# A change to a kernel

A Trainium2 kernel in Tile for eight cores. Each change is traced through the code before it is run; then its result is given, and at the end why.

## The inputs

From the reference program:

~~~python
D_MODEL = 1024
BATCH = 1
SEQ = 1024
DEPTH = 1
ATTN_HEADS = 8
ATTN_KV_HEADS = 2
ATTN_HEAD_DIM = 64
ATTN_GROUP = ATTN_HEADS // ATTN_KV_HEADS
WINDOW = 128
ATTN_BLOCK = WINDOW
ATTN_Q_WIDTH = ATTN_HEADS * ATTN_HEAD_DIM
ATTN_KV_WIDTH = ATTN_KV_HEADS * ATTN_HEAD_DIM
MLSTM_HEADS = 4
MLSTM_QK_DIM = 64
MLSTM_V_DIM = 128
MLSTM_QK_WIDTH = MLSTM_HEADS * MLSTM_QK_DIM
MLSTM_V_WIDTH = MLSTM_HEADS * MLSTM_V_DIM
MLSTM_CHUNK = 128
CONV_WIDTH = 4
D_FF = -(-(8 * D_MODEL) // (3 * 256)) * 256
NORM_EPS = 1e-6
SPLIT_SIZES = (ATTN_Q_WIDTH, ATTN_KV_WIDTH, ATTN_KV_WIDTH,
               2 * MLSTM_QK_WIDTH, MLSTM_V_WIDTH,
               MLSTM_V_WIDTH, MLSTM_HEADS, MLSTM_HEADS,
               D_MODEL, D_MODEL)
IN_WIDTH = sum(SPLIT_SIZES)
kernel_name = "hybrid_swa_sink_alibi_mlstm_gated_swiglu"
_drawn_inputs = setup_float32
def setup_float32(seed: int = 0) -> dict:
    key = jax.random.key(0)
    ks = jax.random.split(key, 20)
    f32 = jnp.float32
    def nrm(k, shape, scale):
        return jax.random.normal(k, shape, f32) * scale
    return {
        "x": nrm(ks[0], (BATCH, SEQ, D_MODEL), 1.0),
        "norm1_g": 1.0 + nrm(ks[1], (DEPTH, D_MODEL), 0.02),
        "w_in": nrm(ks[2], (DEPTH, D_MODEL, IN_WIDTH), D_MODEL ** -0.5),
        "conv_w": nrm(ks[3], (DEPTH, CONV_WIDTH, 2 * MLSTM_QK_WIDTH), CONV_WIDTH ** -0.5),
        "conv_b": nrm(ks[4], (DEPTH, 2 * MLSTM_QK_WIDTH), 0.01),
        "i_bias": nrm(ks[5], (DEPTH, MLSTM_HEADS), 0.1),
        "f_bias": jnp.linspace(3.0, 6.0, MLSTM_HEADS, dtype=f32)[None, :] + nrm(ks[6], (DEPTH, MLSTM_HEADS), 0.1),
        "mlstm_norm_g": 1.0 + nrm(ks[7], (DEPTH, MLSTM_V_WIDTH), 0.02),
        "attn_sinks": nrm(ks[8], (DEPTH, ATTN_HEADS), 0.5),
        "w_attn_branch": nrm(ks[9], (DEPTH, ATTN_Q_WIDTH, D_MODEL), ATTN_Q_WIDTH ** -0.5),
        "w_mlstm_branch": nrm(ks[10], (DEPTH, MLSTM_V_WIDTH, D_MODEL), MLSTM_V_WIDTH ** -0.5),
        "w_out": nrm(ks[11], (DEPTH, D_MODEL, D_MODEL), D_MODEL ** -0.5),
        "norm2_g": 1.0 + nrm(ks[12], (DEPTH, D_MODEL), 0.02),
        "w_ffn_gate": nrm(ks[13], (DEPTH, D_MODEL, D_FF), D_MODEL ** -0.5),
        "w_ffn_up": nrm(ks[14], (DEPTH, D_MODEL, D_FF), D_MODEL ** -0.5),
        "w_ffn_down": nrm(ks[15], (DEPTH, D_FF, D_MODEL), D_FF ** -0.5),
        "final_norm_g": 1.0 + nrm(ks[16], (D_MODEL,), 0.02),
    }
def setup_float32(seed=0):
    import zlib
    import numpy as np
    out = dict(_drawn_inputs(seed))
    spreads = {}
    factors = {'norm1_g': 3.939,
     'conv_b': 30.729,
     'i_bias': 64.0,
     'mlstm_norm_g': 8.0,
     'attn_sinks': 32.361,
     'norm2_g': 4.062,
     'final_norm_g': 8.167}
    for name, (base, spread) in spreads.items():
        noise = np.random.default_rng([zlib.crc32(name.encode()), seed]).standard_normal(out[name].shape)
        drawn = base * np.exp(spread * noise) if base else spread * noise
        out[name] = __import__('jax').numpy.asarray(drawn.astype(out[name].dtype))
    for name, factor in factors.items():
        out[name] = (out[name] * factor).astype(out[name].dtype)
    return out
def setup_inputs():
    return {k: jnp.asarray(v).astype(jnp.bfloat16) for k, v in setup_float32(0).items()}
~~~

## The kernel

This version passes the check below. Parts that the changes do not touch are left out, as marked.

~~~python
import numpy as np
import ml_dtypes
import concourse.bass as bass
from concourse import mybir
from concourse.libnrt import PhysicalAddress, get_dma_mask_from_physical, logical_to_physical_core_id
BF = mybir.dt.bfloat16
F32 = mybir.dt.float32
ACT = mybir.ActivationFunctionType
OP = mybir.AluOpType
POOL = mybir.EngineType.Pool
GROUPS = [list(range(8))]
EPS = 1e-6
P = 128
def input_shard_spec():
    return {
        "w_ffn_gate": (None, None, "hbm"),
        "w_ffn_up": (None, None, "hbm"),
        "w_ffn_down": (None, "hbm", None),
    }
def phys_of_rank(arm, r):
    lg = arm.logical - arm.logical % 8 + r
    return logical_to_physical_core_id(lg, arm.node_id_4 & 1, trn_type="TRN2")
def xfer(arm, r, src, dst, sem, mask):
    pa = PhysicalAddress.from_phys(phys_of_rank(arm, r))
    return bass.RemoteDMATransfer(dma_engine_mask=mask, srcs=[src],
                                  dsts=[bass.Dst(dst, rid=pa.rid, pnc=pa.pnc, write_sem=sem.sem)])
def split_masks(arm, ranks):
    me = arm.pa.phys
    free = 0xffff
    per = 16 // len(ranks)
    order = sorted(ranks, key=lambda r: bin(get_dma_mask_from_physical(me, phys_of_rank(arm, r))).count("1"))
    res = {}
    for r in order:
        m = get_dma_mask_from_physical(me, phys_of_rank(arm, r)) & free
        bits = [e for e in range(16) if m >> e & 1][:per]
        assert len(bits) == per
        res[r] = sum(1 << e for e in bits)
        free &= ~res[r]
    return res
NRING = 9
FREE = 2
def const_arrays():
    i = np.arange(P)
    dist = i[:, None] - np.arange(2 * P)[None, :] + P
    cb = np.zeros((P, 3 * P), np.float32)
    cb[:, 0:P] = np.eye(P)
    cb[:, P:2 * P] = np.where(i[:, None] <= i[None, :], 0.0, -1e30)
    cb[:, 2 * P:] = np.roll(np.eye(P), 64, axis=1)
    ad = np.zeros((8, P, 2 * P), np.float32)
    for c in range(8):
        ok = (dist >= 0) & (dist < P) & ((c > 0) | (np.arange(2 * P)[None, :] >= P))
        ad[c] = np.where(ok, -dist, -1e30)
    tb = np.zeros((8, 64), np.float32)
    for c in range(8):
        for s in range(8):
            j = 7 - s
            tb[c, s] = 1.0 if j < c else 0.0
            tb[c, 8 + s] = 0.0 if j < c else -1e30
        tb[c, 16] = 0.0 if c == 0 else 1.0 / 16
        for h in range(8):
            tb[c, 24 + h] = 2.0 ** -((h + 4 * (c % 2)) % 8 + 1)
# ... lines 62 to 66 left out
    b = ml_dtypes.bfloat16
    return cb.astype(b), ad.astype(b), tb, sel.astype(b)
def kernel(tc, ins, outs):
    nc = tc.nc
    cb_np, ad_np, tb_np, sel_np = const_arrays()
    cb_d, ad_d, tb_d, sel_d = (nc.inline_tensor(a, name=n) for a, n in (
        (cb_np, "cst_b"), (ad_np, "cst_ad"), (tb_np, "cst_tb"), (sel_np, "cst_sel")))
    V, S, G, PE, SP = nc.vector, nc.scalar, nc.gpsimd, nc.tensor, nc.sync
    I32 = mybir.dt.int32
    ET = mybir.EngineType
    with tc.sbuf_pool(name="sb", bufs=1) as sb, tc.sbuf_pool(name="wr", bufs=NRING) as wr, \
            tc.psum_pool(name="ps", bufs=8) as psp, \
            tc.manual_schedule(engines={ET.PE, ET.DVE, ET.Activation, ET.Pool, ET.SP}):
        SHARE = {"dw": "t0", "prT": "t0", "pr": "t1",
                 "xs": "tgt", "wT": "t4", "ob": "t4", "xt": "t5", "ds_": "t5", "pr": "t1", "num": "t6", "fR": "t6", "nl": "t7", "xg": "t7", "zm": "t8", "bs": "gR", "uN": "t12", "xr": "t12", "qT": "t13", "osb": "t13", "scw": "t14", "oT": "t14", "jk": "t15", "dgf2": "t15", "mq": "t16", "hT": "t16", "xo": "xo", "dgf": "t17", "dgr": "t17", "sc": "t10", "hf_": "t10", "cv": "t11", "hh": "t11", "th": "t9"}
        def T(name, shape, dt=BF):
            return sb.tile(shape, dt, name=name, tag=SHARE.get(name, name))
        def PS(name, dt=F32):
            return psp.tile([P, 512 if dt == F32 else 1024], dt, name=name, tag="ps")
        def rsqrt16(name, x, n, fill=()):
            y, b = T(name + "_y", [P, n], F32), T(name + "_b", [P, n], F32)
            fill = list(fill)
            def gap():
                if fill:
                    fill.pop(0)()
            V.tensor_scalar(out=y[:].bitcast(I32), in0=x.bitcast(I32), scalar1=-0.5, scalar2=float(0x5f3759df), op0=OP.mult, op1=OP.add)
            gap()
            for c in (3.0, 12.0):
                if n == 1:
                    V.tensor_scalar(out=b[:], in0=y[:], scalar1=y[:], scalar2=x, op0=OP.mult, op1=OP.mult)
                else:
                    V.tensor_tensor(out=b[:], in0=y[:], in1=y[:], op=OP.mult)
                    gap()
# ... lines 100 to 103 left out
            assert not fill
            return y
        def after(ins_, dep):
            tc.add_manual_dep(ins_.ins, dep.ins.name, mybir.DependencyInfo(mybir.DependencyClass.Sync, mybir.DependencyReason.DATA), reason="pace")
        X = ins["x"][0]
        W = ins["w_in"][0]
        xo, xt = T("xo", [P, 1024]), T("xt", [3, 1024])
        cb, vec, vcw, vg1 = T("cb", [P, 3 * P]), T("vec", [16, P]), T("vcw", [16, P]), T("vg1", [8, P])
        tb, wif = T("tb", [P, 64], F32), T("wif", [P, 8, 8])
        bif, snk, nsnk = T("bif", [P, 8]), T("snk", [P, 8]), T("nsnk", [P, 8], F32)
        sel, ad = T("sel", [4, 4 * P]), T("ad", [P, 256])
        fgb = T("fgb", [P, 1024])
        stream, depth = [], [2]
        def piece(out, in_):
            i = SP.dma_start(out=out, in_=in_)
            if len(stream) >= FREE + 2:
                after(i, stream[-depth[0]])
            stream.append(i)
            return i
        def wcols(src, lo, n, nk=8, dyn=None, tag="w"):
            t = wr.tile([P, 4096 if tag == "w" else 2048], BF, name=tag, tag=tag, bufs=NRING if tag == "w" else 5)
            v = t[:, 0:nk * n].rearrange("p (k c) -> p k c", k=nk)
            cs = src[:, lo:lo + n] if dyn is None else src[:, bass.ds(dyn, n)]
            cs = cs.rearrange("(k p) c -> p k c", p=P)
            m = nk // 2 if nk * n > 2048 else nk
            return v, [piece(v[:, i:i + m], cs[:, i:i + m]) for i in range(0, nk, m)]
        def mqk_piece(k, n):
            return piece(w_mqk[:, k:k + n], W[k * P:(k + n) * P, 768:1280].rearrange("(k p) c -> p k c", p=P))
        def wrows(src, lo, nk, dyn=None):
            t = wr.tile([P, 4096], BF, name="w", tag="w", bufs=NRING)
            v = t[:, 0:nk * 1024].rearrange("p (k c) -> p k c", k=nk)
            rs_ = (src[lo:lo + nk * P, :] if dyn is None else src[bass.ds(dyn, nk * P), :]).rearrange("(k p) c -> p k c", p=P)
            return v, [piece(v[:, i:min(i + 2, nk)], rs_[:, i:min(i + 2, nk)]) for i in range(0, nk, 2)]
        w_mqk = wr.tile([P, 4096], BF, name="w", tag="w", bufs=NRING)[:].rearrange("p (k c) -> p k c", k=8)
        mqk_piece(0, 2)
        SP.dma_start(out=cb[:, 0:P], in_=cb_d.ap()[:, 0:P])
        SP.dma_start(out=vg1[:], in_=ins["norm1_g"].rearrange("a (k p) -> (a k) p", p=P))
        pa_ = nc.scalar.partition_id()
        S.dma_start(out=xo[:], in_=X[bass.ds(pa_ * P, P), :])
        S.dma_start(out=xt[:], in_=X[bass.ds(((pa_ + 7) % 8) * P + 125, 3), :])
        mqk_piece(2, 2)
        SP.dma_start(out=cb[:, P:3 * P], in_=cb_d.ap()[:, P:3 * P])
        mqk_piece(4, 4)
        SP.dma_start(out=wif[:], in_=W[:, 2304:2312].rearrange("(k p) c -> p k c", p=P))
        pid = nc.sync.partition_id()
        half = pid % 2
        SP.dma_start(out=tb[:], in_=tb_d.ap()[bass.ds(pid, 1), :].broadcast_to([P, 64]))
        other = (pid + 1) % 2
        w_mv = wr.tile([P, 4096], BF, name="w", tag="w", bufs=NRING)[:].rearrange("p (k c) -> p k c", k=8)
        depth[0] = 3
        for k, n in ((0, 2), (2, 2), (4, 4)):
            piece(w_mv[:, k:k + n], W[k * P:(k + n) * P, 1280:1792].rearrange("(k p) c -> p k c", p=P))
        for i, hx in enumerate((half, other)):
            SP.dma_start(out=snk[:, 4 * i:4 * i + 4], in_=ins["attn_sinks"][0:1, bass.ds(hx * 4, 4)].broadcast_to([P, 4]))
        SP.dma_start(out=ad[:], in_=ad_d.ap()[bass.ds(pid, 1), :, :].rearrange("a p c -> (a p) c"))
        w_kv, _ = wcols(W, 512, 256, tag="wh")
        depth[0] = 2
        w_q, _ = wcols(W, 0, 256, dyn=half * 256, tag="wh")
        w_mo, _ = wcols(W, 0, 256, dyn=half * 256 + 1792, tag="wh")
        w_ga, _ = wcols(W, 0, 512, dyn=half * 512 + 2312)
        w_gm, _ = wcols(W, 0, 512, dyn=half * 512 + 3336)
        depth[0] = 3
        w_at = []
        for hx in (half, other):
            w_at.append(wr.tile([P, 2048], BF, name="wh", tag="wh", bufs=5)[:].rearrange("p (k c) -> p k c", k=4))
            for i, hy in enumerate((half, other)):
                rows = ins["w_attn_branch"][0][bass.ds(hy * 256, 256), bass.ds(hx * 512, 512)].rearrange("(k p) c -> p k c", p=P)
                if i == 0:
                    piece(w_at[-1][:, 0:2], rows)
                else:
                    stream[-1] = SP.dma_start(out=w_at[-1][:, 2:4], in_=rows)
        w_ml = [wcols(ins["w_mlstm_branch"][0], 0, 512, nk=4, dyn=hx * 512, tag="wh")[0] for hx in (half, other)]
        w_o = [wrows(ins["w_out"][0], 0, 4, dyn=hx * 512)[0] for hx in (half, other)]
        ident, maskT, swp = cb[:, 0:P], cb[:, P:2 * P], cb[:, 2 * P:3 * P]
        trib, onesb, onesf = T("trib", [P, P]), T("onesb", [P, P]), T("onesf", [P, P], F32)
        sct, stS = T("sct", [P, 8], F32), T("stS", [P, 258])
        rsc, ra = T("rsc", [P, 8, 8], F32), T("ra", [P, 8, 258])
        ro = T("ro", [P, 8, 1024])
        va = T("va", [P, 4, 132])
        rQ, kr = T("rQ", [P, 2, P]), T("kr", [P, P])
        rTo = T("rTo", [P, 256])
        rTA, rTM = T("rTA", [P, 4, P]), T("rTM", [P, 4, P])
        rR = T("rR", [P, P], F32)
        rF, rD = T("rF", [P, 8, P]), T("rD", [P, 1024])
        rU, rKV = T("rU", [P, 8, P]), T("rKV", [P, 3 * P])
        wsrc = T("wsrc", [P, 512])
        V.memset(wsrc[:], 0.0)
        V.memset(onesf[:], 1.0)
        V.memset(onesb[:], 1.0)
        V.memset(rsc[:], 0.0)
        V.memset(ra[:], 0.0)
        V.memset(va[:, :, 128:132], 1.0)
        pv_ = nc.vector.partition_id()
        half_v, other_v = pv_ % 2, (pv_ + 1) % 2
        warm = T("warm", [P, 1], F32)
        S.activation(out=warm[:], in_=onesf[:, 0:1], func=ACT.Softplus)
        G.dma_start(out=vcw[:], in_=ins["conv_w"][0].rearrange("a (k p) -> (a k) p", p=P))
        G.dma_start(out=bif[:, 0:4], in_=ins["i_bias"][0:1, :].broadcast_to([P, 4]))
        G.dma_start(out=bif[:, 4:8], in_=ins["f_bias"][0:1, :].broadcast_to([P, 4]))
        G.dma_start(out=vec[0:4, :], in_=ins["conv_b"].rearrange("a (k p) -> (a k) p", p=P))
        G.dma_start(out=vec[12:16, :], in_=ins["mlstm_norm_g"].rearrange("a (k p) -> (a k) p", p=P))
        G.dma_start(out=vec[4:12, :], in_=ins["norm2_g"].rearrange("a (k p) -> (a k) p", p=P))
        with tc.collective(replica_groups=GROUPS, shared_outs=[rU[:], rQ[:], rTo[:], rKV[:], rsc[:], ra[:], ro[:], rTA[:], rTM[:], rF[:], rR[:], rD[:]], sems=21) as cc:
            s_u, s_to, s_q, s_kv, s_sc, s_state, s_ta, s_tm, s_f, s_r, s_d, *sg = cc.sems
            sg, sl = sg[:7], sg[7:]
            loc, sent = [], []
            def settle(lag):
                while len(sent) > lag:
                    slot, n, src = sent.pop(0)
                    if n:
                        cc.wait_inc(slot, n, acquire_for_writing=[src], block_collective=True)
                        continue
                    for arm in tc.SwitchCoreId([POOL], n=256):
                        if arm.logical % 8 < 7:
                            cc.wait_inc(slot, 2 * (7 - arm.logical % 8), acquire_for_writing=[src], block_collective=True)
            def begin(n, src):
                settle(2)
                loc.append(sl[len(loc) % 3])
                sent.append((loc[-1], n, src))
            def pair_send(src, dst, sem):
                begin(16, src)
                for arm in tc.SwitchCoreId([POOL], n=256):
                    cc.remote_dma_fused([xfer(arm, arm.logical % 8 ^ 1, src, dst, sem, 0xffff)], local_sem=loc[-1])
                cc.wait_inc(sem, 16, acquire=[dst])
            def all_send(src, dst, sem):
                begin(14, src)
                for arm in tc.SwitchCoreId([POOL], n=256):
                    rk = arm.logical % 8
                    others = [r for r in range(8) if r != rk]
                    ms = split_masks(arm, others)
                    cc.remote_dma_fused([xfer(arm, r, src, dst[:, 7 - rk], sem, ms[r]) for r in others], local_sem=loc[-1])
                cc.wait_inc(sem, 14, acquire=[dst[:]])
            def later_send(src, dst, sem):
                settle(2)
                slot = sl[len(loc) % 3]
                loc.append(slot)
                sent.append((slot, None, src))
                for arm in tc.SwitchCoreId([POOL], n=256):
                    rk = arm.logical % 8
                    ms = split_masks(arm, [r for r in range(8) if r != rk])
                    if rk < 7:
                        cc.remote_dma_fused([xfer(arm, r, src, dst[:, 7 - rk], sem, ms[r]) for r in range(rk + 1, 8)], local_sem=slot)
                    if rk:
                        cc.wait_inc(sem, 2 * rk, acquire=[dst[:]])
            def next_send(src, dst, sem):
                begin(8, src)
                for arm in tc.SwitchCoreId([POOL], n=256):
                    r = (arm.logical % 8 + 1) % 8
                    m = get_dma_mask_from_physical(arm.pa.phys, phys_of_rank(arm, r))
                    bits = [e for e in range(16) if m >> e & 1][:8]
                    assert len(bits) == 8
                    cc.remote_dma_fused([xfer(arm, r, src, dst, sem, sum(1 << e for e in bits))], local_sem=loc[-1])
                cc.wait_inc(sem, 8, acquire=[dst])
            G.tensor_scalar(out=trib[:], in0=maskT, scalar1=0.0, scalar2=None, op0=OP.is_ge)
            G.dma_start(out=sel[:], in_=sel_d.ap())
# ... lines 259 to 266 left out
            def warm_pe(n):
                for _ in range(n):
                    PE.matmul(pwarm[:], lhsT=wsrc[:, 0:P], rhs=wsrc[:], start=True, stop=True)
# ... lines 270 to 278 left out
            def dw_build(E, t):
                for j in range(4):
                    E.tensor_scalar(out=dw[:, 4 * j + t], in0=ident, scalar1=cwc[:, 4 * j + t:4 * j + t + 1], scalar2=None, op0=OP.mult)
            pu = {}
            def x_t(x_, c):
                pu[c] = [PS("pu", BF) for _ in range(2)]
                for k in range(8):
                    PE.transpose(pu[c][k // 4][:, (k % 4) * P:(k % 4 + 1) * P], x_[:, k * P:(k + 1) * P], ident)
            def u_out(a):
                V.tensor_tensor(out=uT[:, 4 * a:4 * a + 4, P:2 * P], in0=pu[1][a][:, 0:512].rearrange("p (q t) -> p q t", q=4),
                                in1=g1[:, 4 * a:4 * a + 4].unsqueeze(2).to_broadcast([P, 4, P]), op=OP.mult)
            y, b_ = T("y", [P, 4], F32), T("b_", [P, 4], F32)
            MAGIC = float(0x5f3759df)
            def chain(E, c, flag, np_=P):
                x1, y1, b1 = ms[0:np_, c:c + 1], y[0:np_, c:c + 1], b_[0:np_, c:c + 1]
                yield E.tensor_scalar(out=x1, in0=ss[0:np_, c:c + 1], scalar1=1.0 / 1024, scalar2=EPS, op0=OP.mult, op1=OP.add)
                yield E.tensor_scalar(out=y1.bitcast(I32), in0=x1.bitcast(I32), scalar1=-0.5, scalar2=MAGIC, op0=OP.mult, op1=OP.add)
                for k in (3.0, 12.0):
                    yield E.tensor_scalar(out=b1, in0=y1, scalar1=y1, scalar2=x1, op0=OP.mult, op1=OP.mult)
                    yield E.tensor_scalar(out=y1, in0=b1, scalar1=k, scalar2=y1, op0=OP.subtract, op1=OP.mult)
                yield E.tensor_scalar(out=rt[:] if c == 3 else rs[:, c:c + 1], in0=y1, scalar1=flag, scalar2=None, op0=OP.mult)
            rt, dgt, dgf = T("rt", [3, 1], F32), T("dgt", [3, 3], F32), T("dgf", [P, P], F32)
            NT = P + 3
# ... lines 302 to 308 left out
            def dw1(E, t, j):
                E.tensor_scalar(out=dw[:, 4 * j + t], in0=ident, scalar1=cwc[:, 4 * j + t:4 * j + t + 1], scalar2=None, op0=OP.mult)
# ... lines 311 to 325 left out
            def dw_act(t, js):
                for j in js:
                    S.activation(out=dw[:, 4 * j + t], in_=ident, func=ACT.Copy, scale=cwc[:, 4 * j + t:4 * j + t + 1])
# ... lines 329 to 332 left out
            def mqk_mm(t, ks):
                for k in ks:
                    PE.matmul(pm[t // 2][:, (t % 2) * NT:(t % 2 + 1) * NT], lhsT=w_mqk[:, k, t * P:(t + 1) * P], rhs=uT[:, k, 125:256],
                              start=k == 0 and t % 2 == 0, stop=k == 7 and t % 2 == 1)
            def mqk_out(a, lo, hi):
                V.tensor_tensor(out=mq[:, 2 * a:2 * a + 2, lo:hi], in0=pm[a][:, 0:2 * NT].rearrange("p (a t) -> p a t", a=2)[:, :, lo:hi],
                                in1=rep[:, 125 + lo:125 + hi].unsqueeze(1).to_broadcast([P, 2, hi - lo]), op=OP.mult)
# ... lines 340 to 368 left out
            def mv_mm(ks):
                for k in ks:
                    PE.matmul(pmv[:], lhsT=uo(k), rhs=w_mv[:, k], start=k == 0, stop=k == 7)
# ... lines 372 to 391 left out
            def bias_build(E, hs):
                for h in hs:
                    E.tensor_scalar(out=bs[:, h], in0=ad[:], scalar1=tb[:, 24 + h:25 + h], scalar2=None, op0=OP.mult)
# ... lines 395 to 410 left out
            def conv_mm(t):
                for j in range(4):
                    PE.matmul(pcv[t][:, 0:P], lhsT=dw[:, 4 * j + t], rhs=mq[:, t, j:j + P], start=j == 0, stop=j == 3)
            def conv_th(t):
                S.activation(out=th[:, t], in_=pcv[t][:, 0:P], func=ACT.Tanh, scale=0.5, bias=hb[:, t:t + 1])
            def conv_cv(t):
                S.activation(out=cv[:, t], in_=pcv[t][:, 0:P], func=ACT.Identity, bias=cbias[:, t:t + 1])
            def conv_qk(t):
                V.scalar_tensor_tensor(out=qk[:, t:t + 2], in0=th[:, t:t + 2], scalar=1.0, in1=cv[:, t:t + 2], op0=OP.add, op1=OP.mult)
# ... lines 420 to 511 left out
            def dgw_build(g, js):
                for j in js:
                    V.tensor_scalar(out=dgw[:, g, j], in0=ident, scalar1=ws[:, g, 1 + j:2 + j], scalar2=None, op0=OP.mult)
# ... lines 515 to 525 left out
            def softmax(hs):
                for h in hs:
                    V.tensor_tensor_reduce(out=sc[:, h], in0=SC(h), in1=bs[:, h], scale=-1.0, scalar=nsnk[:, h:h + 1], op0=OP.add, op1=OP.min, accum_out=nmx[:, h:h + 1])
                    S.activation(out=pr[:, h], in_=sc[:, h], func=ACT.Exp, scale=-1.0, bias=nmx[:, h:h + 1], accum_out=den[:, h:h + 1])
            tgA, tgM = T("tgA", [P, 2, 4, P]), T("tgM", [P, 2, 4, P])
            pgt = {}
            def gate_mm(b, wg, a, ts=(0, 1), cs=(0, 1), ks=range(8)):
                if ts[0] == 0 and cs[0] == 0:
                    pgt[b, a] = PS("pgt")
                for t in ts:
                    for c in cs:
                        u = (uN, rU)[c]
                        for k in ks:
                            PE.matmul(pgt[b, a][:, t * 256 + c * P:t * 256 + (c + 1) * P], lhsT=wg[:, k, (2 * a + t) * P:(2 * a + t + 1) * P], rhs=u[:, k], start=k == 0, stop=k == 7)
            def gate_k(b, wg, a, ks):
                if ks[0] == 0:
                    pgt[b, a] = PS("pgt")
                for t in range(2):
                    for c, u in enumerate((uN, rU)):
                        for k in ks:
                            PE.matmul(pgt[b, a][:, t * 256 + c * P:t * 256 + (c + 1) * P], lhsT=wg[:, k, (2 * a + t) * P:(2 * a + t + 1) * P], rhs=u[:, k],
                                      start=k == 0 and t == 0 and c == 0, stop=k == 7 and t == 1 and c == 1)
            def gate_act(b, a):
                S.activation(out=(tgA, tgM)[b][:, :, 2 * a:2 * a + 2].rearrange("p c t x -> p t c x"), in_=pgt[b, a][:].rearrange("p (t c x) -> p t c x", t=2, c=2), func=ACT.Tanh, scale=0.5)
            sc_ps = {a: PS("asc") for a in (0, 2, 1, 3)}
            SC = lambda h: sc_ps[2 * (h % 2) + h // 4][:, (h // 2 % 2) * 256:(h // 2 % 2 + 1) * 256]
            def scores(hs):
                for h in hs:
                    o, c = 64 * (h % 2), (0 if h % 2 == h // 4 else P)
                    for hf, src in enumerate((rKV, kv)):
                        PE.matmul(SC(h)[:, hf * P:(hf + 1) * P], lhsT=(qT[o:o + 64, 0, h // 2] if h < 4 else rQ[o:o + 64, h // 2 - 2]), rhs=src[o:o + 64, (c if hf else P - c):(c if hf else P - c) + P], start=True, stop=True)
# ... lines 557 to 602 left out
            def hh_half(i):
                hs = bass.ds((half_v, other_v)[i] * 2, 2)
                V.scalar_tensor_tensor(out=hh[:, hs], in0=(to[:, 0], rTo[:])[i].rearrange("p (h v) -> p h v", h=2), scalar=1.0,
                                       in1=num[:, hs, 0:P], op0=OP.add, op1=OP.mult)
# ... lines 607 to 630 left out
            def branch_mm(w, src, hx):
                py = PS("py")
                for t in range(4):
                    for k in range(4):
                        PE.matmul(py[:, t * P:(t + 1) * P], lhsT=w[hx][:, k, t * P:(t + 1) * P], rhs=src[:, k], start=k == 0, stop=k == 3)
                return py
            def branch_out(py, b, hx, dst):
                V.scalar_tensor_tensor(out=dst[:, 4 * hx:4 * hx + 4], in0=tgv[b][hx], scalar=1.0,
                                       in1=py[:].rearrange("p (t c) -> p t c", t=4), op0=OP.add, op1=OP.mult)
            def z_add(hx):
                V.tensor_tensor(out=z[:, 4 * hx:4 * hx + 4], in0=z[:, 4 * hx:4 * hx + 4], in1=zm[:, 4 * hx:4 * hx + 4], op=OP.add)
# ... lines 642 to 665 left out
            ym1 = branch_mm(w_ml, hT, 1)
            branch_out(ym1, 1, 1, zm)
            z_add(1)
            px = [PS("px") for _ in range(3)]
            xc = (slice(0, 512), slice(512, 768), slice(768, 1024))
            s2 = T("s2", [P, 2], F32)
            x2b, fR = T("x2b", [P, 1024]), T("fR", [P, 8, P])
            pf = [PS("pf", BF) for _ in range(4)]
            pfk = lambda k: pf[k // 2][:, (k % 2) * P:(k % 2 + 1) * P]
            r0, dgf2 = T("r0", [P, 1], F32), T("dgf2", [P, 2, P])
            def out_mm(a, ks):
                for k in ks:
                    PE.matmul(px[a][:, 0:xc[a].stop - xc[a].start], lhsT=z[:, k], rhs=w_o[k // 4][:, k % 4, xc[a]], start=k == 0, stop=k == 7)
            def x2_out(a, lo=0, hi=None):
                hi = hi or xc[a].stop - xc[a].start
                cs = slice(xc[a].start + lo, xc[a].start + hi)
                V.tensor_tensor(out=x2b[:, cs], in0=px[a][:, lo:hi], in1=xo[:, cs], op=OP.add)
            def x2_t(ks):
                for k in ks:
                    PE.transpose(pfk(k), x2b[:, k * P:(k + 1) * P], ident)
            for a in range(3):
                out_mm(a, range(4))
# ... lines 688 to 698 left out
            for k in range(4):
                S.activation(out=fR[:, k], in_=pfk(k), func=ACT.Copy, scale=g2[:, k:k + 1])
            x2_t((4, 5))
            S.activation(out=junk[:, 0:512], in_=x2b[:, 0:512], func=ACT.Square, accum_out=s2[:, 0:1])
            S.activation(out=junk[:, 512:1024], in_=x2b[:, 512:1024], func=ACT.Square, accum_out=s2[:, 1:2])
            def fR_out(k):
                V.tensor_tensor(out=fR[:, k:k + 2], in0=pf[k // 2][:, 0:256].rearrange("p (t c) -> p t c", t=2), in1=g2[:, k:k + 2].unsqueeze(2).to_broadcast([P, 2, P]), op=OP.mult)
            widths = (512, 512, 384)
            wg_t, off = [], 0
            for n in widths:
                wg_t.append((wcols(ins["w_ffn_gate"][0], off, n)[0], wcols(ins["w_ffn_up"][0], off, n)[0]))
                depth[0] = 2 + len(wg_t) // 2
                off += n
            wd_t = [wrows(ins["w_ffn_down"][0], 512 * i, nk)[0] for i, nk in enumerate((4, 4, 3))]
            SP.dma_start(out=fgb[:], in_=ins["final_norm_g"].rearrange("(a f) -> a f", a=1).broadcast_to([P, 1024]))
            hf_ = T("hf_", [P, 11, 256])
            rf2 = [T("rf2", [P, P], F32), rR]
            def ffn_mm(p_, w, nt, src):
                for t in range(nt):
                    for k in range(8):
                        PE.matmul(p_[:, t * P:(t + 1) * P], lhsT=w[:, k, t * P:(t + 1) * P], rhs=src[:, k], start=k == 0, stop=k == 7)
            def ffn_rep(r_):
                prp = PS("prp")
                V.tensor_scalar(out=dgf2[:, 0], in0=ident, scalar1=r_, scalar2=None, op0=OP.mult)
                V.scalar_tensor_tensor(out=dgf2[:, 1], in0=ident, scalar=r_, in1=dgf2[:, 0], op0=OP.mult, op1=OP.subtract)
                for i in range(2):
                    PE.matmul(prp[:, 0:P], lhsT=onesb[:], rhs=dgf2[:, i], start=i == 0, stop=i == 1)
                S.activation(out=rf2[0][:], in_=prp[:, 0:P], func=ACT.Copy, scale=1.0 / 16)
            def ffn_act(i, c, p1, p2):
                n = widths[i]
                nt = n // P
                v3 = lambda t: t[:, 0:n].rearrange("p (t c) -> p t c", t=nt)
                r4 = rf2[c][:].unsqueeze(1).to_broadcast([P, nt, P])
                gR = sb.tile([P, 512], F32, name="gR", bufs=1)
                sgt, uR = sb.tile([P, 512], BF, name="sgt", bufs=2), sb.tile([P, 512], BF, name="uR", bufs=2)
                V.tensor_tensor(out=v3(gR), in0=v3(p1), in1=r4, op=OP.mult)
                S.activation(out=sgt[:, 0:n], in_=gR[:, 0:n], func=ACT.Silu)
                V.tensor_tensor(out=v3(uR), in0=v3(p2), in1=r4, op=OP.mult)
                V.tensor_tensor(out=hf_[:, 4 * i:4 * i + nt, c * P:(c + 1) * P], in0=v3(uR), in1=v3(sgt), op=OP.mult)
            def ffn_up(i, c, src):
                p1, p2 = PS("p1"), PS("p2")
                ffn_mm(p1, wg_t[i][0], widths[i] // P, src)
                ffn_mm(p2, wg_t[i][1], widths[i] // P, src)
                ffn_act(i, c, p1, p2)
            p1, p2 = PS("p1"), PS("p2")
            def p1_k(ks, p_=p1, w=wg_t[0][0]):
                for k in ks:
                    for t in range(4):
                        PE.matmul(p_[:, t * P:(t + 1) * P], lhsT=w[:, k, t * P:(t + 1) * P], rhs=fR[:, k], start=k == 0 and t == 0, stop=k == 7 and t == 3)
            p1_k((0, 1))
            fR_out(4)
            x2_t((6, 7))
            fR_out(6)
            pair_send(fR[:], rF[:], s_f)
            p1_k(range(2, 8))
            V.tensor_tensor(out=r0[:], in0=s2[:, 0:1], in1=s2[:, 1:2], op=OP.add)
            V.tensor_scalar(out=r0[:], in0=r0[:], scalar1=1.0 / 1024, scalar2=EPS, op0=OP.mult, op1=OP.add)
            r2 = rsqrt16("r2", r0[:], 1)
            p1_k(range(8), p2, wg_t[0][1])
            ffn_rep(r2[:])
            pair_send(rf2[0][:], rR[:], s_r)
            ffn_act(0, 0, p1, p2)
            p1, p2 = PS("p1"), PS("p2")
            ffn_mm(p1, wg_t[0][0], 4, rF)
            ffn_mm(p2, wg_t[0][1], 4, rF)
            ffn_act(0, 1, p1, p2)
            ffn_up(1, 0, fR)
            ffn_up(1, 1, rF)
            ffn_up(2, 1, rF)
            ffn_up(2, 0, fR)
            def down(c, a, p_, stop):
                for ft in range(11):
                    PE.matmul(p_[:], lhsT=hf_[:, ft, c * P:(c + 1) * P], rhs=wd_t[ft // 4][:, ft % 4, a * 512:(a + 1) * 512], start=ft == 0, stop=stop and ft == 10)
            pdp, pdo = [PS("pdn") for _ in range(2)], [PS("pdn") for _ in range(2)]
            ds_ = T("ds_", [P, 1024])
            for a in range(2):
                down(1, a, pdp[a], True)
            V.tensor_copy(out=ds_[:, 0:512], in_=pdp[0][:])
            S.copy(out=ds_[:, 512:1024], in_=pdp[1][:])
            pair_send(ds_[:], rD[:], s_d)
            settle(0)
            warm4 = T("warm4", [P, 1], F32)
            S.activation(out=warm4[:], in_=onesf[:, 0:1], func=ACT.Sqrt)
            s3, e3, r3 = T("s3", [P, 3], F32), T("e3", [P, 1], F32), T("r3", [P, 1], F32)
            xg, ob, xr = T("xg", [P, 1024]), T("ob", [P, 1024]), T("xr", [P, 512], F32)
            xs = T("xs", [P, 2, 256], F32)[:, 0]
            V.tensor_tensor(out=xr[:], in0=x2b[:, 0:512], in1=rD[:, 0:512], op=OP.add)
            V.tensor_tensor(out=xs, in0=x2b[:, 512:768], in1=rD[:, 512:768], op=OP.add)
            down(0, 0, pdo[0], True)
            V.tensor_tensor(out=xr[:], in0=pdo[0][:], in1=xr[:], op=OP.add)
            S.activation(out=junk[:, 0:512], in_=xr[:], func=ACT.Square, accum_out=s3[:, 0:1])
            V.tensor_tensor(out=xg[:, 0:512], in0=xr[:], in1=fgb[:, 0:512], op=OP.mult)
            pq2 = (pdo[1], PS("pdn"))
            for i in range(2):
                cs = slice(512 + 256 * i, 768 + 256 * i)
                if i:
                    PE.matmul(pq2[i][:, 0:256], lhsT=ident, rhs=x2b[:, cs], start=True, stop=False)
                    PE.matmul(pq2[i][:, 0:256], lhsT=ident, rhs=rD[:, cs], start=False, stop=False)
                for ft in range(11):
                    PE.matmul(pq2[i][:, 0:256], lhsT=hf_[:, ft, 0:P], rhs=wd_t[ft // 4][:, ft % 4, cs], start=ft == 0 and i == 0, stop=ft == 10)
                xi = pq2[1][:, 0:256] if i else xs
                if i == 0:
                    V.tensor_tensor(out=xs, in0=pq2[0][:, 0:256], in1=xs, op=OP.add)
                S.activation(out=junk[:, cs], in_=xi, func=ACT.Square, accum_out=s3[:, i + 1:i + 2])
                if i == 0:
                    V.tensor_tensor(out=e3[:], in0=s3[:, 0:1], in1=s3[:, 1:2], op=OP.add)
                    V.tensor_scalar(out=e3[:], in0=e3[:], scalar1=1.0 / 1024, scalar2=EPS, op0=OP.mult, op1=OP.add)
                else:
                    S.activation(out=r3[:], in_=s3[:, 2:3], func=ACT.Sqrt, scale=1.0 / 1024, bias=e3[:])
                V.tensor_tensor(out=xg[:, cs], in0=xi, in1=fgb[:, cs], op=OP.mult)
            V.reciprocal(out=r3[:], in_=r3[:])
            V.tensor_scalar(out=ob[:], in0=xg[:], scalar1=r3[:], scalar2=None, op0=OP.mult)
            order = (1, 2, 4, 3, 5, 6, 7)
            for arm in tc.SwitchCoreId([POOL], n=256):
                rk = arm.logical % 8
                m = get_dma_mask_from_physical(arm.pa.phys, phys_of_rank(arm, 0)) if rk else 0
                if rk:
                    cc.remote_dma_fused([xfer(arm, 0, ob[:], ro[:, rk], sg[rk - 1], m)])
                else:
                    for r in order:
                        cc.wait_inc(sg[r - 1], bin(get_dma_mask_from_physical(phys_of_rank(arm, r), arm.pa.phys)).count("1"), acquire=[ro[:, r]])
        oo = outs[0][0].rearrange("(r p) c -> p r c", p=128)
        for arm in tc.SwitchCoreId([ET.SP], n=256):
            if arm.logical % 8 == 0:
                SP.dma_start(out=oo[:, 0], in_=ob[:])
                for r in order:
                    SP.dma_start(out=oo[:, r], in_=ro[:, r])
~~~

## The check

Each version is built for the chip and then run in the instruction-level simulator with its race detector on. The run must end, and the outputs must be finite and agree with the reference within bounds. A version can fail by a data race, a semaphore race, a deadlock, NaN or inf, wrong values, a read of memory that it has not written, or a refusal by the build. The simulator fills memory that was never written with NaN and refuses most reads of bytes that still belong to an earlier tile. Tile gives a tile its slot at its first write; tiles of one tag take their slots in the order in which the code first writes them, while other ready work may be reordered; a deadlock over slots is found when the kernel is built.

## Change 1, to the kernel above

~~~diff
--- before.py
+++ after.py
@@ -15,7 +15,7 @@
     return {
         "w_ffn_gate": (None, None, "hbm"),
         "w_ffn_up": (None, None, "hbm"),
-        "w_ffn_down": (None, "hbm", None),
+        "w_ffn_down": (None, None, "hbm"),
     }
 def phys_of_rank(arm, r):
     lg = arm.logical - arm.logical % 8 + r
@@ -78,7 +78,7 @@
             tc.psum_pool(name="ps", bufs=8) as psp, \
             tc.manual_schedule(engines={ET.PE, ET.DVE, ET.Activation, ET.Pool, ET.SP}):
         SHARE = {"dw": "t0", "prT": "t0", "pr": "t1",
-                 "xs": "tgt", "wT": "t4", "ob": "t4", "xt": "t5", "ds_": "t5", "pr": "t1", "num": "t6", "fR": "t6", "nl": "t7", "xg": "t7", "zm": "t8", "bs": "gR", "uN": "t12", "xr": "t12", "qT": "t13", "osb": "t13", "scw": "t14", "oT": "t14", "jk": "t15", "dgf2": "t15", "mq": "t16", "hT": "t16", "xo": "xo", "dgf": "t17", "dgr": "t17", "sc": "t10", "hf_": "t10", "cv": "t11", "hh": "t11", "th": "t9"}
+                 "xs": "t13", "X2": "t5", "R2": "t14", "warm4": "warm2", "wT": "t4", "ob": "t4", "xt": "t5", "ds_": "t5", "pr": "t1", "num": "t6", "fR": "t6", "nl": "t7", "xg": "t7", "zm": "t8", "bs": "gR", "uN": "t12", "xr": "t12", "qT": "t13", "osb": "t13", "scw": "t14", "oT": "t14", "jk": "t15", "dgf2": "t15", "mq": "t16", "hT": "t16", "xo": "xo", "dgf": "t17", "dgr": "t17", "sc": "t10", "hf2": "t10", "F2": "t0", "cv": "t11", "hh": "t11", "th": "t9"}
         def T(name, shape, dt=BF):
             return sb.tile(shape, dt, name=name, tag=SHARE.get(name, name))
         def PS(name, dt=F32):
@@ -112,7 +112,7 @@
         tb, wif = T("tb", [P, 64], F32), T("wif", [P, 8, 8])
         bif, snk, nsnk = T("bif", [P, 8]), T("snk", [P, 8]), T("nsnk", [P, 8], F32)
         sel, ad = T("sel", [4, 4 * P]), T("ad", [P, 256])
-        fgb = T("fgb", [P, 1024])
+        fgb = T("fgb", [P, 512])
         stream, depth = [], [2]
         def piece(out, in_):
             i = SP.dma_start(out=out, in_=in_)
@@ -178,13 +178,13 @@
         trib, onesb, onesf = T("trib", [P, P]), T("onesb", [P, P]), T("onesf", [P, P], F32)
         sct, stS = T("sct", [P, 8], F32), T("stS", [P, 258])
         rsc, ra = T("rsc", [P, 8, 8], F32), T("ra", [P, 8, 258])
-        ro = T("ro", [P, 8, 1024])
+        ro = T("ro", [P, 8, 2, 516])
         va = T("va", [P, 4, 132])
         rQ, kr = T("rQ", [P, 2, P]), T("kr", [P, P])
         rTo = T("rTo", [P, 256])
         rTA, rTM = T("rTA", [P, 4, P]), T("rTM", [P, 4, P])
         rR = T("rR", [P, P], F32)
-        rF, rD = T("rF", [P, 8, P]), T("rD", [P, 1024])
+        rF, rX, rH = T("rF", [P, 8, P]), T("rX", [P, 512]), T("rH", [P, 2, 11, P])
         rU, rKV = T("rU", [P, 8, P]), T("rKV", [P, 3 * P])
         wsrc = T("wsrc", [P, 512])
         V.memset(wsrc[:], 0.0)
@@ -203,9 +203,8 @@
         G.dma_start(out=vec[0:4, :], in_=ins["conv_b"].rearrange("a (k p) -> (a k) p", p=P))
         G.dma_start(out=vec[12:16, :], in_=ins["mlstm_norm_g"].rearrange("a (k p) -> (a k) p", p=P))
         G.dma_start(out=vec[4:12, :], in_=ins["norm2_g"].rearrange("a (k p) -> (a k) p", p=P))
-        with tc.collective(replica_groups=GROUPS, shared_outs=[rU[:], rQ[:], rTo[:], rKV[:], rsc[:], ra[:], ro[:], rTA[:], rTM[:], rF[:], rR[:], rD[:]], sems=21) as cc:
-            s_u, s_to, s_q, s_kv, s_sc, s_state, s_ta, s_tm, s_f, s_r, s_d, *sg = cc.sems
-            sg, sl = sg[:7], sg[7:]
+        with tc.collective(replica_groups=GROUPS, shared_outs=[rU[:], rQ[:], rTo[:], rKV[:], rsc[:], ra[:], ro[:], rTA[:], rTM[:], rF[:], rR[:], rX[:], rH[:]], sems=19) as cc:
+            s_u, s_to, s_q, s_kv, s_sc, s_state, s_ta, s_tm, s_f, s_r, s_x, s_h0, s_h1, s_h2, s_e, s_o, *sl = cc.sems
             loc, sent = [], []
             def settle(lag):
                 while len(sent) > lag:
@@ -709,9 +708,15 @@
                 wg_t.append((wcols(ins["w_ffn_gate"][0], off, n)[0], wcols(ins["w_ffn_up"][0], off, n)[0]))
                 depth[0] = 2 + len(wg_t) // 2
                 off += n
-            wd_t = [wrows(ins["w_ffn_down"][0], 512 * i, nk)[0] for i, nk in enumerate((4, 4, 3))]
-            SP.dma_start(out=fgb[:], in_=ins["final_norm_g"].rearrange("(a f) -> a f", a=1).broadcast_to([P, 1024]))
-            hf_ = T("hf_", [P, 11, 256])
+            wd_t = [wr.tile([P, 4096], BF, name="w", tag="w", bufs=NRING)[:].rearrange("p (k c) -> p k c", k=8) for _ in range(3)]
+            wd = lambda ft: wd_t[ft // 8][:, ft % 8]
+            for lo in (0, 4, 8, 11, 15, 16, 20):
+                n = {0: 4, 4: 4, 8: 3, 11: 4, 15: 1, 16: 4, 20: 2}[lo]
+                row = (half if lo < 11 else other) * 1408 + (lo if lo < 11 else lo - 11) * P
+                piece(wd_t[lo // 8][:, lo % 8:lo % 8 + n], ins["w_ffn_down"][0][bass.ds(row, n * P), :].rearrange("(k p) c -> p k c", p=P))
+            SP.dma_start(out=fgb[:], in_=ins["final_norm_g"].rearrange("(a f) -> a f", a=1)[:, bass.ds(half * 512, 512)].broadcast_to([P, 512]))
+            hf2, F2, R2, X2 = T("hf2", [P, 2, 11, P]), T("F2", [P, 2, 8, P]), T("R2", [P, 2, P], F32), T("X2", [P, 2, 512])
+            slot = (half_v, other_v)
             rf2 = [T("rf2", [P, P], F32), rR]
             def ffn_mm(p_, w, nt, src):
                 for t in range(nt):
@@ -724,22 +729,28 @@
                 for i in range(2):
                     PE.matmul(prp[:, 0:P], lhsT=onesb[:], rhs=dgf2[:, i], start=i == 0, stop=i == 1)
                 S.activation(out=rf2[0][:], in_=prp[:, 0:P], func=ACT.Copy, scale=1.0 / 16)
-            def ffn_act(i, c, p1, p2):
+            def ffn_act(i, r_, dst, p1, p2):
                 n = widths[i]
                 nt = n // P
                 v3 = lambda t: t[:, 0:n].rearrange("p (t c) -> p t c", t=nt)
-                r4 = rf2[c][:].unsqueeze(1).to_broadcast([P, nt, P])
+                r4 = r_.unsqueeze(1).to_broadcast([P, nt, P])
                 gR = sb.tile([P, 512], F32, name="gR", bufs=1)
                 sgt, uR = sb.tile([P, 512], BF, name="sgt", bufs=2), sb.tile([P, 512], BF, name="uR", bufs=2)
                 V.tensor_tensor(out=v3(gR), in0=v3(p1), in1=r4, op=OP.mult)
                 S.activation(out=sgt[:, 0:n], in_=gR[:, 0:n], func=ACT.Silu)
                 V.tensor_tensor(out=v3(uR), in0=v3(p2), in1=r4, op=OP.mult)
-                V.tensor_tensor(out=hf_[:, 4 * i:4 * i + nt, c * P:(c + 1) * P], in0=v3(uR), in1=v3(sgt), op=OP.mult)
-            def ffn_up(i, c, src):
+                V.tensor_tensor(out=dst, in0=v3(uR), in1=v3(sgt), op=OP.mult)
+            def hf_first(c):
+                return hf2[:].rearrange("p c f t -> p (c f) t")[:, bass.ds(slot[c] * 11, 4)]
+            def to_slot(c, f_, r_, x_):
+                V.tensor_copy(out=F2[:].rearrange("p c k t -> p (c k) t")[:, bass.ds(slot[c] * 8, 8)], in_=f_)
+                V.tensor_copy(out=R2[:].rearrange("p c t -> p (c t)")[:, bass.ds(slot[c] * P, P)], in_=r_)
+                V.tensor_copy(out=X2[:].rearrange("p c t -> p (c t)")[:, bass.ds(slot[c] * 512, 512)], in_=x_)
+            def ffn_up(i, c):
                 p1, p2 = PS("p1"), PS("p2")
-                ffn_mm(p1, wg_t[i][0], widths[i] // P, src)
-                ffn_mm(p2, wg_t[i][1], widths[i] // P, src)
-                ffn_act(i, c, p1, p2)
+                ffn_mm(p1, wg_t[i][0], widths[i] // P, F2[:, c])
+                ffn_mm(p2, wg_t[i][1], widths[i] // P, F2[:, c])
+                ffn_act(i, R2[:, c], hf2[:, c, 4 * i:4 * i + widths[i] // P], p1, p2)
             p1, p2 = PS("p1"), PS("p2")
             def p1_k(ks, p_=p1, w=wg_t[0][0]):
                 for k in ks:
@@ -757,69 +768,70 @@
             p1_k(range(8), p2, wg_t[0][1])
             ffn_rep(r2[:])
             pair_send(rf2[0][:], rR[:], s_r)
-            ffn_act(0, 0, p1, p2)
+            begin(16, x2b[:])
+            for arm in tc.SwitchCoreId([POOL], n=256):
+                lo = 512 * (1 - arm.logical % 2)
+                cc.remote_dma_fused([xfer(arm, arm.logical % 8 ^ 1, x2b[:, lo:lo + 512], rX[:], s_x, 0xffff)], local_sem=loc[-1])
+            cc.wait_inc(s_x, 16, acquire=[rX[:]])
+            ffn_act(0, rf2[0][:], hf_first(0), p1, p2)
+            to_slot(0, fR[:], rf2[0][:], x2b[:, bass.ds(half_v * 512, 512)])
             p1, p2 = PS("p1"), PS("p2")
             ffn_mm(p1, wg_t[0][0], 4, rF)
             ffn_mm(p2, wg_t[0][1], 4, rF)
-            ffn_act(0, 1, p1, p2)
-            ffn_up(1, 0, fR)
-            ffn_up(1, 1, rF)
-            ffn_up(2, 1, rF)
-            ffn_up(2, 0, fR)
-            def down(c, a, p_, stop):
-                for ft in range(11):
-                    PE.matmul(p_[:], lhsT=hf_[:, ft, c * P:(c + 1) * P], rhs=wd_t[ft // 4][:, ft % 4, a * 512:(a + 1) * 512], start=ft == 0, stop=stop and ft == 10)
-            pdp, pdo = [PS("pdn") for _ in range(2)], [PS("pdn") for _ in range(2)]
-            ds_ = T("ds_", [P, 1024])
-            for a in range(2):
-                down(1, a, pdp[a], True)
-            V.tensor_copy(out=ds_[:, 0:512], in_=pdp[0][:])
-            S.copy(out=ds_[:, 512:1024], in_=pdp[1][:])
-            pair_send(ds_[:], rD[:], s_d)
+            to_slot(1, rF[:], rR[:], rX[:])
+            ffn_act(0, rR[:], hf_first(1), p1, p2)
+            epsc = T("epsc", [P, 1], F32)
+            V.memset(epsc[:], EPS)
+            V.memset(ro[:, 0, 0, 512:516], 0.0)
+            ffn_up(1, 0)
+            ffn_up(2, 0)
+            pair_send(hf2[:, 0], rH[:, 0], s_h0)
+            ffn_up(1, 1)
+            pair_send(hf2[:, 1, 0:8], rH[:, 1, 0:8], s_h1)
+            def down(c, p_, lo, n, first=True):
+                for ft in range(22):
+                    src = (hf2, rH)[ft // 11][:, c, ft % 11]
+                    PE.matmul(p_[:, 0:n], lhsT=src, rhs=wd(ft)[:, lo:lo + n], start=first and ft == 0, stop=ft == 21)
+            def row_out(c, lo, n, x_, i):
+                S.activation(out=junk[:, lo:lo + n], in_=x_, func=ACT.Square, accum_out=ro[:, 0, c, 512 + 2 * i:514 + 2 * i].bitcast(F32))
+                V.tensor_tensor(out=ro[:, 0, c, lo:lo + n], in0=x_, in1=fgb[:, lo:lo + n], op=OP.mult)
+            def gather_send(c, sem):
+                for arm in tc.SwitchCoreId([POOL], n=256):
+                    rk = arm.logical % 8
+                    if rk:
+                        cc.remote_dma_fused([xfer(arm, 0, ro[:, 0, c], ro[:, rk, c], sem, get_dma_mask_from_physical(arm.pa.phys, phys_of_rank(arm, 0)))])
+            r4 = T("r4", [P, 2, 4], F32)
+            oo = outs[0][0].rearrange("(q c p) n -> p q c n", p=128, c=2)
+            def finish(c, sem):
+                of = wr.tile([P, 4096], BF, name="w", tag="w", bufs=NRING)[:].rearrange("p (q a f) -> p q a f", q=4, a=2)
+                for arm in tc.SwitchCoreId([POOL, ET.DVE, ET.Activation, ET.SP], n=256):
+                    if arm.logical % 8:
+                        continue
+                    n = sum(bin(get_dma_mask_from_physical(phys_of_rank(arm, r), arm.pa.phys)).count("1") for r in range(1, 8))
+                    cc.wait_inc(sem, n, acquire=[ro[:, 1:8, c]])
+                    V.tensor_reduce(out=r4[:, c], in_=ro[:, :, c, 512:516].bitcast(F32).rearrange("p (q a) f -> p q a f", a=2), axis=mybir.AxisListType.XY, op=OP.add)
+                    S.activation(out=r4[:, c], in_=r4[:, c], func=ACT.Sqrt, scale=1.0 / 1024, bias=epsc[:])
+                    V.reciprocal(out=r4[:, c], in_=r4[:, c])
+                    for q in range(4):
+                        V.tensor_scalar(out=of[:, q], in0=ro[:, 2 * q:2 * q + 2, c, 0:512], scalar1=r4[:, c, q:q + 1], scalar2=None, op0=OP.mult)
+                        SP.dma_start(out=oo[:, q, c], in_=of[:, q].rearrange("p a f -> p (a f)"))
+            pE, pO = PS("pdn"), [PS("pdn") for _ in range(2)]
+            xr, xs = T("xr", [P, 512], F32), T("xs", [P, 256], F32)
+            down(0, pE, 0, 512)
+            V.tensor_tensor(out=xr[:], in0=pE[:], in1=X2[:, 0], op=OP.add)
+            row_out(0, 0, 512, xr[:], 0)
+            gather_send(0, s_e)
+            ffn_up(2, 1)
+            pair_send(hf2[:, 1, 8:11], rH[:, 1, 8:11], s_h2)
             settle(0)
             warm4 = T("warm4", [P, 1], F32)
             S.activation(out=warm4[:], in_=onesf[:, 0:1], func=ACT.Sqrt)
-            s3, e3, r3 = T("s3", [P, 3], F32), T("e3", [P, 1], F32), T("r3", [P, 1], F32)
-            xg, ob, xr = T("xg", [P, 1024]), T("ob", [P, 1024]), T("xr", [P, 512], F32)
-            xs = T("xs", [P, 2, 256], F32)[:, 0]
-            V.tensor_tensor(out=xr[:], in0=x2b[:, 0:512], in1=rD[:, 0:512], op=OP.add)
-            V.tensor_tensor(out=xs, in0=x2b[:, 512:768], in1=rD[:, 512:768], op=OP.add)
-            down(0, 0, pdo[0], True)
-            V.tensor_tensor(out=xr[:], in0=pdo[0][:], in1=xr[:], op=OP.add)
-            S.activation(out=junk[:, 0:512], in_=xr[:], func=ACT.Square, accum_out=s3[:, 0:1])
-            V.tensor_tensor(out=xg[:, 0:512], in0=xr[:], in1=fgb[:, 0:512], op=OP.mult)
-            pq2 = (pdo[1], PS("pdn"))
-            for i in range(2):
-                cs = slice(512 + 256 * i, 768 + 256 * i)
-                if i:
-                    PE.matmul(pq2[i][:, 0:256], lhsT=ident, rhs=x2b[:, cs], start=True, stop=False)
-                    PE.matmul(pq2[i][:, 0:256], lhsT=ident, rhs=rD[:, cs], start=False, stop=False)
-                for ft in range(11):
-                    PE.matmul(pq2[i][:, 0:256], lhsT=hf_[:, ft, 0:P], rhs=wd_t[ft // 4][:, ft % 4, cs], start=ft == 0 and i == 0, stop=ft == 10)
-                xi = pq2[1][:, 0:256] if i else xs
-                if i == 0:
-                    V.tensor_tensor(out=xs, in0=pq2[0][:, 0:256], in1=xs, op=OP.add)
-                S.activation(out=junk[:, cs], in_=xi, func=ACT.Square, accum_out=s3[:, i + 1:i + 2])
-                if i == 0:
-                    V.tensor_tensor(out=e3[:], in0=s3[:, 0:1], in1=s3[:, 1:2], op=OP.add)
-                    V.tensor_scalar(out=e3[:], in0=e3[:], scalar1=1.0 / 1024, scalar2=EPS, op0=OP.mult, op1=OP.add)
-                else:
-                    S.activation(out=r3[:], in_=s3[:, 2:3], func=ACT.Sqrt, scale=1.0 / 1024, bias=e3[:])
-                V.tensor_tensor(out=xg[:, cs], in0=xi, in1=fgb[:, cs], op=OP.mult)
-            V.reciprocal(out=r3[:], in_=r3[:])
-            V.tensor_scalar(out=ob[:], in0=xg[:], scalar1=r3[:], scalar2=None, op0=OP.mult)
-            order = (1, 2, 4, 3, 5, 6, 7)
-            for arm in tc.SwitchCoreId([POOL], n=256):
-                rk = arm.logical % 8
-                m = get_dma_mask_from_physical(arm.pa.phys, phys_of_rank(arm, 0)) if rk else 0
-                if rk:
-                    cc.remote_dma_fused([xfer(arm, 0, ob[:], ro[:, rk], sg[rk - 1], m)])
-                else:
-                    for r in order:
-                        cc.wait_inc(sg[r - 1], bin(get_dma_mask_from_physical(phys_of_rank(arm, r), arm.pa.phys)).count("1"), acquire=[ro[:, r]])
-        oo = outs[0][0].rearrange("(r p) c -> p r c", p=128)
-        for arm in tc.SwitchCoreId([ET.SP], n=256):
-            if arm.logical % 8 == 0:
-                SP.dma_start(out=oo[:, 0], in_=ob[:])
-                for r in order:
-                    SP.dma_start(out=oo[:, r], in_=ro[:, r])
+            finish(0, s_e)
+            down(1, pO[0], 0, 256)
+            V.tensor_tensor(out=xs[:], in0=pO[0][:, 0:256], in1=X2[:, 1, 0:256], op=OP.add)
+            row_out(1, 0, 256, xs[:], 0)
+            PE.matmul(pO[1][:, 0:256], lhsT=ident, rhs=X2[:, 1, 256:512], start=True, stop=False)
+            down(1, pO[1], 256, 256, False)
+            row_out(1, 256, 256, pO[1][:, 0:256], 1)
+            gather_send(1, s_o)
+            finish(1, s_o)
~~~

### Trace

1. The hunks in order.
   - Shard spec: `w_ffn_down` goes from rows to columns.
   - `SHARE`: `xs`→t13, `X2`→t5, `R2`→t14, `warm4`→warm2, `hf2`→t10, `F2`→t0.
   - `fgb` is 512 wide, `ro` is `[P, 8, 2, 516]`, and `rD` gives way to `rX` and `rH`.
   - `sems` goes from 21 to 19.
   - `wd_t` becomes three w-ring tiles filled by seven pieces.
   - `ffn_act`, `hf_first`, `to_slot` and `ffn_up` work on token slots.
   - An extra send carries x2b.
   - The down phase, row output, gather and `finish` are rewritten, and `finish` takes two `of` tiles from the ring.

2. Semaphore names. The unpack takes s_u, s_to, s_q, s_kv, s_sc, s_state, s_ta, s_tm, s_f, s_r, s_x, s_h0, s_h1, s_h2, s_e, s_o. That is 16, and 19 − 16 = 3 remain for `sl`, which `sl[len(loc) % 3]` needs. `settle(2)` in `begin` leaves at most two unsettled sends before the third slot is taken again. Each pair send with mask 0xffff makes 16 local increments, and `begin(16, ...)` matches.

3. Down weights. Tile 0 gets k 0..3 and 4..7. Tile 1 gets lo=8 (indices 0..2), lo=11 (3..6) and lo=15 (7). Tile 2 gets lo=16 (0..3) and lo=20 (4..5). `wd(21)` is tile 2, index 5, the last one written. Rows: lo=15 starts at other*1408+4*128, lo=16 at +5*128, and lo=20 covers 9 and 10. The end is at most 1408+1408 = 2816. All 22 feature blocks are written and each meets the right row.

4. Feature order. `down` takes `hf2` for ft 0..10 (own half) and `rH` for 11..21 (the partner's). The weights use `half` first, then `other`. Does this now depend on which shard a core holds? Yes, it needs shard index equal to rank parity for both column shards. Nothing printed assigns them otherwise, and the printed lines only use parity. The Trainium skill does not say how shards are numbered.

5. Token slots. On an odd core `slot` = (1, 0). `hf_first(0)` writes blocks 11..14, which is hf2[:, 1, 0:4], and `to_slot(0, ...)` writes F2 blocks 8..15, R2 128..255 and X2 512..1023. The partner's data goes to slot 0. Slot c thus means the rank 2q+c tokens on both cores. hf2[:, c] receives 0:4 from the dynamic write, 4:8 from `ffn_up(1, c)` and 8:11 from `ffn_up(2, c)`. Those cover all eleven blocks.

6. Residual. An even rank sends lo = 512 and an odd rank lo = 0, so each sends the partner's columns. The receiver waits `cc.wait_inc(s_x, 16, acquire=[rX[:]])` before `to_slot(1, ...)`. Its own part is x2b at `half_v * 512`. X2 therefore holds both token blocks in own columns, and `fgb` uses the same columns.

7. Is `rH` ever read early? `pair_send(hf2[:, 0], rH[:, 0], s_h0)` precedes `down(0, ...)`. Slot 1 is sent as 0:8 under s_h1 and 8:11 under s_h2, both waited before `down(1, ...)`. `ffn_up(2, 1)` writes hf2[:, 1, 8:11], while the s_h1 send reads 0:8. The byte ranges are disjoint, and each semaphore has one sender and one wait of 16.

8. Shared tags. F2 is 2*8*128*2 = 4096 bytes, and dw's 16 blocks of 128 bf16 are also 4096. X2 is 2048, as xt was. hf2 is 5632, as `hf_` was. R2 is 1024, as oT (four blocks of P) is. Earlier owners: xt and dw belong to the front, oT and qT to attention, before FFN. No reader of the old tile comes after the new first write in the printed lines.

9. Space. rH adds 5632, rX 1024, ro 128; rD gives back 2048, fgb 1024, and s3, e3, r3 go while epsc and r4 come. That is roughly 3.7 KB more, less whatever ob, xg and the old xs forced on their tags. The total cannot be formed because tiles are in left-out lines, so this remains a residual risk.

10. Ring `w`. In first-write order: mqk, mv, ga, gm, o0, o1, six gate/up tiles (7..12), wd (13..15), then `of` as 16 and 17. With nine slots, tile 16 needs tile 7, `wg_t[0][0]`, last read by `ffn_mm(p1, wg_t[0][0], 4, rF)`. Tile 17 needs tile 8, read by the next line. Tiles 13..15 need gm, o0 and o1, finished before FFN. No cycle forms.

11. PSUM. pE, p1, p2, pO[0], pO[1] are first written in that order, and earlier banks are released by their readers. In pO[1], the ident matmul has start=True, and `down(1, pO[1], 256, 256, False)` has none until stop at ft 21, so one group accumulates 256 columns. ACT and DVE both read pO[1] in `row_out`. Could they collide? The PSUM page of the Trainium skill counts a read pair as a collision, but both access one tile and Tile serialises same-bank pairs within a tensor. That closes it.

12. The statistics words. One row is 516 bf16 = 1032 bytes. 512 bf16 is byte 1024, so each fp32 word starts on a multiple of 4 for both c. Are bytes left unwritten? For c=0 the word at 512:514 comes from the accumulator and 514:516 from `V.memset(ro[:, 0, 0, 512:516], 0.0)`. For c=1, i=0 and i=1 write both words. Data columns: 0..511 in one write for c=0, 0..255 and 256..511 for c=1. The sent row is fully written.

13. The reduction. ro[:, :, c, 512:516] as F32 is [P, 8, 2], split to [P, 4, 2, 2], reduced over XY to [P, 4]: the squares of both column halves for each q. Then sqrt(sum/1024 + epsc), with epsc set earlier by DVE, and reciprocal. `of[:, q]` and its input are both [P, 2, 512]. Output rows are q*256+c*128+p and columns a*512+f with rk = 2q+a. This matches step 5.

14. Gather semaphore. Seven senders raise s_e, and core 0 waits the sum of their mask counts, so only full completion of all meets it. s_o is separate. Sources ro[:, 0, c] are not rewritten after their send; row_out(1) writes the adjacent 1032 bytes only. The missing local semaphore leaves no later write exposed.

15. Could cores block each other? Rank 0's Pool waits on s_e after its x, h0, h1 and h2 sends. Rank 1 needs only those and earlier sends from rank 0. Other ranks issue their s_e send before their h2 wait, and that send needs only rH[:, 0]. `finish(1)` follows `gather_send(1)`. No mutual wait.

16. Operands: DVE takes at most one PSUM input (`pE` with X2, pO[1] with fgb), and Pool only sends from SBUF. Dynamic offsets use DVE's own registers on DVE and SP's on SP. The output DMAs are in the SP arm of rank 0 and read `of` after DVE writes it.

17. Weighing. No certain fault was found. The riskiest new access is core 0's read of `ro[:, 2 * q:2 * q + 2, c, 0:512]` filled by remote writes. It is closed by `cc.wait_inc(sem, n, acquire=[ro[:, 1:8, c]])`. The remaining doubts are the SBUF total and the shard numbering of step 4. The forecast is a pass.

Verdict before the run: it passes the check (chance of passing: 73 in 100).

### Result

The version produced NaN or inf.

~~~text
concourse.bass_interp.WorkerFailure: Worker process crashed during simulation: 4 (exit code 1)
Worker 4 raised bass_rust.NonfiniteError: ro_176 has 1 nan elements, 0.0015140503875968993%
~~~

## Trying a fix

The message reports one NaN in `ro_176`. One element at 0.00151405 % makes 66048 elements, or 128*516: one row `ro[:, 0, c]` counted in bf16, the source of `gather_send`. Which c is not shown. The change packs fp32 sums of squares from `accum_out=` behind 512 bf16 values. The sum is finite, but each word's low 16 bits are mantissa bits. Taken as bf16 they are inf or NaN when bits 14 to 7 are all ones, about one word in 256, and a row block has at least 128 such words. `ro = T("ro", [P, 8, 2, 516])` set it off. A repair can carry the sums under their own type. An F32 `ro` does so for source, destination and `shared_outs` together; bf16 views then serve the row data. Other printed F32 payloads, such as `rf2` and `rR`, are already F32.

~~~diff
--- before.py
+++ after.py
@@ -179,5 +179,5 @@
         sct, stS = T("sct", [P, 8], F32), T("stS", [P, 258])
         rsc, ra = T("rsc", [P, 8, 8], F32), T("ra", [P, 8, 258])
-        ro = T("ro", [P, 8, 2, 516])
+        ro = T("ro", [P, 8, 2, 258], F32)
         va = T("va", [P, 4, 132])
         rQ, kr = T("rQ", [P, 2, P]), T("kr", [P, P])
@@ -783,5 +783,5 @@
             epsc = T("epsc", [P, 1], F32)
             V.memset(epsc[:], EPS)
-            V.memset(ro[:, 0, 0, 512:516], 0.0)
+            V.memset(ro[:, 0, 0, 256:258], 0.0)
             ffn_up(1, 0)
             ffn_up(2, 0)
@@ -794,6 +794,6 @@
                     PE.matmul(p_[:, 0:n], lhsT=src, rhs=wd(ft)[:, lo:lo + n], start=first and ft == 0, stop=ft == 21)
             def row_out(c, lo, n, x_, i):
-                S.activation(out=junk[:, lo:lo + n], in_=x_, func=ACT.Square, accum_out=ro[:, 0, c, 512 + 2 * i:514 + 2 * i].bitcast(F32))
-                V.tensor_tensor(out=ro[:, 0, c, lo:lo + n], in0=x_, in1=fgb[:, lo:lo + n], op=OP.mult)
+                S.activation(out=junk[:, lo:lo + n], in_=x_, func=ACT.Square, accum_out=ro[:, 0, c, 256 + i:257 + i])
+                V.tensor_tensor(out=ro[:, 0, c, lo // 2:(lo + n) // 2].bitcast(BF), in0=x_, in1=fgb[:, lo:lo + n], op=OP.mult)
             def gather_send(c, sem):
                 for arm in tc.SwitchCoreId([POOL], n=256):
@@ -810,9 +810,9 @@
                     n = sum(bin(get_dma_mask_from_physical(phys_of_rank(arm, r), arm.pa.phys)).count("1") for r in range(1, 8))
                     cc.wait_inc(sem, n, acquire=[ro[:, 1:8, c]])
-                    V.tensor_reduce(out=r4[:, c], in_=ro[:, :, c, 512:516].bitcast(F32).rearrange("p (q a) f -> p q a f", a=2), axis=mybir.AxisListType.XY, op=OP.add)
+                    V.tensor_reduce(out=r4[:, c], in_=ro[:, :, c, 256:258].rearrange("p (q a) f -> p q a f", a=2), axis=mybir.AxisListType.XY, op=OP.add)
                     S.activation(out=r4[:, c], in_=r4[:, c], func=ACT.Sqrt, scale=1.0 / 1024, bias=epsc[:])
                     V.reciprocal(out=r4[:, c], in_=r4[:, c])
                     for q in range(4):
-                        V.tensor_scalar(out=of[:, q], in0=ro[:, 2 * q:2 * q + 2, c, 0:512], scalar1=r4[:, c, q:q + 1], scalar2=None, op0=OP.mult)
+                        V.tensor_scalar(out=of[:, q], in0=ro[:, 2 * q:2 * q + 2, c, 0:256].bitcast(BF), scalar1=r4[:, c, q:q + 1], scalar2=None, op0=OP.mult)
                         SP.dma_start(out=oo[:, q, c], in_=of[:, q].rearrange("p a f -> p (a f)"))
             pE, pO = PS("pdn"), [PS("pdn") for _ in range(2)]
~~~

The row keeps its 1032 bytes and every offset. The sums now travel as finite fp32 words, and a pair of finite bf16 values also forms a finite fp32 word, because the odd value supplies sign and exponent. Row data is still read and written as bf16. The space total and semaphore counts are unchanged. The new risk is a narrowing view of a strided slice. A fault in `finish` or the last gather may have been hidden, so a pass is likely but not sure. Chance of passing: 77 in 100.

The patched version passed the check.

The pass confirms the dtype in which the row is sent as the fault. The six changed lines ran together, on the simulator and not on a chip, so none is proven alone, and the run does not show which c held the NaN. The same bytes travel and the same sums are formed, so the patch quiets the check rather than mending arithmetic. It adds no order and gives up no part of the change. No other printed place needs it.

## Why change 1 failed

The rule that decides the case is that the elements of a `remote_dma_fused` send have to be finite in the dtype of the send's access. No printed line or message states it. The message's count fits it, and the passing run, whose patch changes only the dtype in which the same bytes are viewed, bears it out.

Before the change the last send was `ob[:]` into `ro[:, rk]`, bf16 values only. The sums stayed in `s3`, an F32 tile that was never sent.

On a chip the DMA copies the bytes and the reduction reads them as F32, so only the checker objects.

The trace in hindsight. Step 12 stopped too early. It noted that "each fp32 word starts on a multiple of 4" and that "The sent row is fully written", but did not ask whether covered and aligned bytes are also finite in the dtype of the send. The printed `.bitcast(F32)` on a slice of a bf16 tile, next to an uncast `ro[:, 0, c]` in the send, showed the question. Step 17 named core 0's read of the landed data as the riskiest access and passed over the send of the sum words. The patched version leaves that read's bytes and its acquire as they were.

Step 15 is false in its mechanism: "Rank 0's Pool waits on s_e" is not so. `cc.wait_inc(sem, n, acquire=...)` itself executes nothing and delays later accesses of the acquired buffer. Of the printed `cc.wait_inc` calls, only those with `block_collective=True` in `settle` run as Pool waits. No mutual wait follows either way. The same holds for step 6's "The receiver waits", step 7's "waited" and step 14's "core 0 waits": the acquire orders the later accesses of `rX`, `rH` and `ro`. Step 15 also says that the s_e send "needs only rH[:, 0]". Its row also needs `X2[:, 0]`, and on an odd rank that block comes from `rX`.

Step 8 gave oT's size, which no printed line states.

To carry over. When fp32 words are packed into a bf16 tile through a bitcast, look for every later access, a remote send above all, that takes those bytes in the tile's own dtype, since the low half of a finite fp32 can be a bf16 NaN or inf. Declaring the tile fp32 and bitcasting the finite bf16 payload avoids this.
